# Tail of the second feed-forward product and the final norm: PSUM placement of the last output columns and the adds that consume them

A Trainium2 kernel in raw Bass, reviewed for correctness before it was run.

## The reference

~~~python
import math
import jax, jax.numpy as jnp
from jax import lax
import numpy as np
D_MODEL = 1024
BATCH = 1
SEQ = 256
DEPTH = 1
PLE_DIM = 256
N_DIFF_HEADS = 8
DIFF_HEAD_DIM = 64
DIFF_V_DIM = 2 * DIFF_HEAD_DIM
N_RET_HEADS = 4
RET_KEY_DIM = 128
RET_VAL_DIM = 2 * RET_KEY_DIM
D_FF = 4 * D_MODEL
Q_BLOCK = 128
RET_CHUNK = 128
EPS = 1e-6
DIFF_QK_W = N_DIFF_HEADS * 2 * DIFF_HEAD_DIM
DIFF_V_W = N_DIFF_HEADS * DIFF_V_DIM
RET_QK_W = N_RET_HEADS * RET_KEY_DIM
RET_V_W = N_RET_HEADS * RET_VAL_DIM
IN_SPLITS = (DIFF_QK_W, DIFF_QK_W, DIFF_V_W,
             RET_QK_W, RET_QK_W, RET_V_W, RET_V_W,
             D_MODEL, D_MODEL)
D_IN = sum(IN_SPLITS)
def rms_norm(x, g):
    xf = x.astype(jnp.float32)
    y = xf * lax.rsqrt(jnp.mean(xf * xf, axis=-1, keepdims=True) + EPS)
    return (y * g.astype(jnp.float32)).astype(x.dtype)
def alibi_slopes(n_heads):
    return 2.0 ** (-8.0 * jnp.arange(1, n_heads + 1, dtype=jnp.float32) / n_heads)
def diff_attention(q, k, v, lam):
    B, S, H, _, d = q.shape
    e = v.shape[-1]
    n_blocks = S // Q_BLOCK
    scale = d ** -0.5
    kpos = jnp.arange(S)
    slopes = alibi_slopes(H)[:, None, None, None]
    def block(i):
        start = i * Q_BLOCK
        qb = lax.dynamic_slice_in_dim(q, start, Q_BLOCK, axis=1)
        s = jnp.einsum('bqhcd,bkhcd->bhcqk', qb, k).astype(jnp.float32) * scale
        qpos = start + jnp.arange(Q_BLOCK)
        dist = (qpos[:, None] - kpos[None, :]).astype(jnp.float32)
        logits = jnp.where(dist >= 0, s - slopes * dist, -jnp.inf)
        probs = jax.nn.softmax(logits, axis=-1)
        a = probs[:, :, 0] - lam * probs[:, :, 1]
        return jnp.einsum('bhqk,bkhe->bqhe', a.astype(v.dtype), v)
    out = lax.map(block, jnp.arange(n_blocks))
    return out.transpose(1, 0, 2, 3, 4).reshape(B, S, H, e)
def retention(q, k, v):
    B, S, H, dk = q.shape
    dv = v.shape[-1]
    C = RET_CHUNK
    n_chunks = S // C
    dt = q.dtype
    log_gamma = jnp.log(1.0 - 2.0 ** (-5.0 - jnp.arange(H, dtype=jnp.float32)))
    pos = jnp.arange(C, dtype=jnp.float32)
    rel = pos[:, None] - pos[None, :]
    decay_intra = jnp.where(rel >= 0, jnp.exp(log_gamma[:, None, None] * rel), 0.0).astype(dt)
    q_decay = jnp.exp(log_gamma[None, :] * (pos[:, None] + 1.0)).astype(dt)
    k_decay = jnp.exp(log_gamma[:, None] * (C - 1.0 - pos[None, :])).astype(dt)
    chunk_decay = jnp.exp(log_gamma * C).astype(dt)
    k = k * (dk ** -0.5)
    to_chunks = lambda t: t.reshape(B, n_chunks, C, H, t.shape[-1]).transpose(1, 0, 2, 3, 4)
    qc, kc, vc = to_chunks(q), to_chunks(k), to_chunks(v)
    def step(R, inp):
        qi, ki, vi = inp
        s = jnp.einsum('bnhk,bmhk->bhnm', qi, ki) * decay_intra
        intra = jnp.einsum('bhnm,bmhv->bnhv', s, vi)
        cross = jnp.einsum('bnhk,bhkv->bnhv', qi, R) * q_decay[None, :, :, None]
        R_new = R * chunk_decay[None, :, None, None] + jnp.einsum('bmhk,bmhv,hm->bhkv', ki, vi, k_decay)
        return R_new, intra + cross
    R0 = jnp.zeros((B, H, dk, dv), dt)
    _, out = lax.scan(step, R0, (qc, kc, vc))
    return out.transpose(1, 0, 2, 3, 4).reshape(B, S, H, dv)
def first_inputs(seed: int = 0) -> dict:
    key = jax.random.key(seed)
    ks = jax.random.split(key, 24)
    f32 = jnp.float32
    nrm = lambda k, shape, s: (jax.random.normal(k, shape, f32) * s)
    gain = lambda k, shape: 1.0 + 0.02 * jax.random.normal(k, shape, f32)
    L = DEPTH
    return {
        "x": nrm(ks[0], (BATCH, SEQ, D_MODEL), 1.0),
        "p": nrm(ks[1], (DEPTH, BATCH, SEQ, PLE_DIM), 1.0),
        "g_mix": gain(ks[2], (L, D_MODEL)),
        "w_in": nrm(ks[3], (L, D_MODEL, D_IN), D_MODEL ** -0.5),
        "lam_q1": nrm(ks[4], (L, DIFF_HEAD_DIM), 0.1),
        "lam_k1": nrm(ks[5], (L, DIFF_HEAD_DIM), 0.1),
        "lam_q2": nrm(ks[6], (L, DIFF_HEAD_DIM), 0.1),
        "lam_k2": nrm(ks[7], (L, DIFF_HEAD_DIM), 0.1),
        "g_diff_sub": gain(ks[8], (L, DIFF_V_DIM)),
        "g_ret_sub": gain(ks[9], (L, N_RET_HEADS, RET_VAL_DIM)),
        "w_branch_diff": nrm(ks[10], (L, DIFF_V_W, D_MODEL), DIFF_V_W ** -0.5),
        "w_branch_ret": nrm(ks[11], (L, RET_V_W, D_MODEL), RET_V_W ** -0.5),
        "w_out": nrm(ks[12], (L, D_MODEL, D_MODEL), D_MODEL ** -0.5),
        "g_mlp": gain(ks[13], (L, D_MODEL)),
        "w_ff1": nrm(ks[14], (L, D_MODEL, D_FF), D_MODEL ** -0.5),
        "w_ff2": nrm(ks[15], (L, D_FF, D_MODEL), D_FF ** -0.5),
        "g_ple": gain(ks[16], (L, D_MODEL)),
        "w_ple_gate": nrm(ks[17], (L, D_MODEL, D_MODEL), D_MODEL ** -0.5),
        "w_ple": nrm(ks[18], (L, PLE_DIM, D_MODEL), PLE_DIM ** -0.5),
        "g_final": gain(ks[19], (D_MODEL,)),
    }
def first_block(x, p, g_mix, w_in, lam_q1, lam_k1, lam_q2, lam_k2, g_diff_sub, g_ret_sub,
              w_branch_diff, w_branch_ret, w_out, g_mlp, w_ff1, w_ff2, g_ple, w_ple_gate,
              w_ple, g_final):
    B, S, _ = x.shape
    split_idx = list(np.cumsum(IN_SPLITS)[:-1])
    for i in range(DEPTH):
        h = rms_norm(x, g_mix[i])
        proj = h @ w_in[i]
        qa, ka, va, qr, kr, vr, gr, gate_a, gate_r = jnp.split(proj, split_idx, axis=-1)
        lam_init = 0.8 - 0.6 * math.exp(-0.3 * i)
        lam = (jnp.exp(jnp.sum(lam_q1[i] * lam_k1[i]).astype(jnp.float32))
               - jnp.exp(jnp.sum(lam_q2[i] * lam_k2[i]).astype(jnp.float32)) + lam_init)
        qa = qa.reshape(B, S, N_DIFF_HEADS, 2, DIFF_HEAD_DIM)
        ka = ka.reshape(B, S, N_DIFF_HEADS, 2, DIFF_HEAD_DIM)
        va = va.reshape(B, S, N_DIFF_HEADS, DIFF_V_DIM)
        ya = diff_attention(qa, ka, va, lam)
        ya = (rms_norm(ya, g_diff_sub[i]) * (1.0 - lam_init)).reshape(B, S, DIFF_V_W)
        qr = qr.reshape(B, S, N_RET_HEADS, RET_KEY_DIM)
        kr = kr.reshape(B, S, N_RET_HEADS, RET_KEY_DIM)
        vr = vr.reshape(B, S, N_RET_HEADS, RET_VAL_DIM)
        yr = rms_norm(retention(qr, kr, vr), g_ret_sub[i]).reshape(B, S, RET_V_W)
        yr = jax.nn.silu(gr) * yr
        mixed = (jax.nn.sigmoid(gate_a) * (ya @ w_branch_diff[i])
                 + jax.nn.sigmoid(gate_r) * (yr @ w_branch_ret[i]))
        x = x + mixed @ w_out[i]
        h2 = rms_norm(x, g_mlp[i])
        x = x + jnp.square(jax.nn.relu(h2 @ w_ff1[i])) @ w_ff2[i]
        gate_p = jax.nn.sigmoid(rms_norm(x, g_ple[i]) @ w_ple_gate[i])
        x = x + gate_p * (p[i] @ w_ple[i])
    return rms_norm(x, g_final)
D_MIX = D_MODEL
MLA_HEADS = 8
MLA_NOPE = 64
MLA_ROPE = 32
MLA_V = 64
MLA_Q_RANK = 384
MLA_KV_RANK = 256
ROPE_BASE = 10000.0
MOBA_HEADS = 8
MOBA_HEAD_DIM = 64
MOBA_BLOCK = 256
MOBA_TOPK = 3
D_FF_2 = 2816
FFN_RES = 0.5
NEG_INF = -1e30
IN_SPLITS_2 = (MLA_Q_RANK, MLA_KV_RANK, MLA_ROPE,
             MOBA_HEADS * MOBA_HEAD_DIM, MOBA_HEADS * MOBA_HEAD_DIM, MOBA_HEADS * MOBA_HEAD_DIM)
D_IN_2 = sum(IN_SPLITS_2)
D_CAT = MLA_HEADS * MLA_V + MOBA_HEADS * MOBA_HEAD_DIM
def rms_norm_2(x, g):
    xf = x.astype(jnp.float32)
    y = xf * lax.rsqrt(jnp.mean(xf * xf, axis=-1, keepdims=True) + EPS)
    return (y * g.astype(jnp.float32)).astype(x.dtype)
def swiglu(x, w_gate, w_up, w_down):
    return (jax.nn.silu(x @ w_gate) * (x @ w_up)) @ w_down
def apply_rope(x, pos):
    r = x.shape[-1]
    half = r // 2
    inv = jnp.power(ROPE_BASE, -jnp.arange(half, dtype=jnp.float32) * 2.0 / r)
    ang = pos.astype(jnp.float32)[:, :, None, None] * inv
    cos, sin = jnp.cos(ang), jnp.sin(ang)
    xf = x.astype(jnp.float32)
    x1, x2 = xf[..., :half], xf[..., half:]
    out = jnp.concatenate([x1 * cos - x2 * sin, x1 * sin + x2 * cos], axis=-1)
    return out.astype(x.dtype)
def alibi_slopes_2(n_heads):
    return jnp.exp2(-8.0 * jnp.arange(1, n_heads + 1, dtype=jnp.float32) / n_heads)
def mla_attention(c_q, c_kv, k_rope, pos, q_norm, w_uq, kv_norm, w_ukv):
    B, S, _ = c_q.shape
    H = MLA_HEADS
    q = (rms_norm_2(c_q, q_norm) @ w_uq).reshape(B, S, H, MLA_NOPE + MLA_ROPE)
    q = jnp.concatenate([q[..., :MLA_NOPE], apply_rope(q[..., MLA_NOPE:], pos)], axis=-1)
    kv = (rms_norm_2(c_kv, kv_norm) @ w_ukv).reshape(B, S, H, MLA_NOPE + MLA_V)
    k_nope, v = kv[..., :MLA_NOPE], kv[..., MLA_NOPE:]
    k_r = apply_rope(k_rope[:, :, None, :], pos)
    k = jnp.concatenate([k_nope, jnp.broadcast_to(k_r, (B, S, H, MLA_ROPE))], axis=-1)
    scale = (MLA_NOPE + MLA_ROPE) ** -0.5
    key_idx = jnp.arange(S)
    def one_block(start):
        qb = lax.dynamic_slice_in_dim(q, start, Q_BLOCK, axis=1)
        s = jnp.einsum('bqhd,bkhd->bhqk', qb, k).astype(jnp.float32) * scale
        q_idx = start + jnp.arange(Q_BLOCK)
        s = jnp.where(key_idx[None, :] <= q_idx[:, None], s, NEG_INF)
        p = jax.nn.softmax(s, axis=-1).astype(v.dtype)
        return jnp.einsum('bhqk,bkhd->bqhd', p, v)
    out = lax.map(one_block, jnp.arange(0, S, Q_BLOCK))
    return jnp.moveaxis(out, 0, 1).reshape(B, S, H * MLA_V)
def moba_attention(q, k, v, pos):
    B, S, H, D = q.shape
    L = MOBA_BLOCK
    NB = -(-S // L)
    pad = NB * L - S
    kp = jnp.pad(k, ((0, 0), (0, pad), (0, 0), (0, 0)))
    vp = jnp.pad(v, ((0, 0), (0, pad), (0, 0), (0, 0)))
    pp = jnp.pad(pos, ((0, 0), (0, pad)))
    k_sel = min(MOBA_TOPK, NB)
    scale = D ** -0.5
    slopes = alibi_slopes_2(H)
    kb = kp.reshape(B, NB, L, H, D)
    k_mean = jnp.mean(kb.astype(jnp.float32), axis=2).astype(k.dtype)
    kb_h = kb.transpose(0, 3, 1, 2, 4)
    vb_h = vp.reshape(B, NB, L, H, D).transpose(0, 3, 1, 2, 4)
    pos_b = pp.reshape(B, NB, L)
    bi = jnp.arange(B)[:, None, None, None]
    hi = jnp.arange(H)[None, :, None, None]
    def one_block(start):
        qb = lax.dynamic_slice_in_dim(q, start, Q_BLOCK, axis=1)
        pq = lax.dynamic_slice_in_dim(pos, start, Q_BLOCK, axis=1)
        own = start // L
        gate = jnp.einsum('bqhd,bnhd->bhqn', qb, k_mean).astype(jnp.float32)
        gate = jnp.where((jnp.arange(NB) < own)[None, None, None, :], gate, NEG_INF)
        _, idx = lax.top_k(gate, k_sel)
        valid = jnp.arange(k_sel) < own
        kg = kb_h[bi, hi, idx]
        vg = vb_h[bi, hi, idx]
        pg = pos_b[bi, idx]
        dist_sel = jnp.abs(pq[:, None, :, None, None] - pg).astype(jnp.float32)
        s_sel = jnp.einsum('bqhd,bhqkld->bhqkl', qb, kg).astype(jnp.float32) * scale
        s_sel = s_sel - slopes[None, :, None, None, None] * dist_sel
        s_sel = jnp.where(valid[None, None, None, :, None], s_sel, NEG_INF)
        k_own = lax.dynamic_slice_in_dim(kp, own * L, L, axis=1)
        v_own = lax.dynamic_slice_in_dim(vp, own * L, L, axis=1)
        p_own_pos = lax.dynamic_slice_in_dim(pp, own * L, L, axis=1)
        dist_own = jnp.abs(pq[:, None, :, None] - p_own_pos[:, None, None, :]).astype(jnp.float32)
        s_own = jnp.einsum('bqhd,blhd->bhql', qb, k_own).astype(jnp.float32) * scale
        s_own = s_own - slopes[None, :, None, None] * dist_own
        causal = (own * L + jnp.arange(L))[None, :] <= (start + jnp.arange(Q_BLOCK))[:, None]
        s_own = jnp.where(causal[None, None], s_own, NEG_INF)
        s = jnp.concatenate([s_sel.reshape(B, H, Q_BLOCK, k_sel * L), s_own], axis=-1)
        p = jax.nn.softmax(s, axis=-1).astype(v.dtype)
        p_sel = p[..., :k_sel * L].reshape(B, H, Q_BLOCK, k_sel, L)
        p_o = p[..., k_sel * L:]
        return (jnp.einsum('bhqkl,bhqkld->bqhd', p_sel, vg)
                + jnp.einsum('bhql,blhd->bqhd', p_o, v_own))
    out = lax.map(one_block, jnp.arange(0, S, Q_BLOCK))
    return jnp.moveaxis(out, 0, 1).reshape(B, S, H * D)
def second_inputs(seed: int = 0) -> dict:
    key = jax.random.key(seed)
    ks = jax.random.split(key, 20)
    def dense(k, fan_in, fan_out):
        return jax.random.normal(k, (DEPTH, fan_in, fan_out), jnp.float32) * fan_in ** -0.5
    def gain(k, n):
        return 1.0 + 0.02 * jax.random.normal(k, (DEPTH, n), jnp.float32)
    x = jax.random.normal(ks[0], (BATCH, SEQ, D_MODEL), jnp.float32)
    positions = jnp.broadcast_to(jnp.arange(SEQ, dtype=jnp.int32)[None, :], (BATCH, SEQ))
    return {
        "x": x,
        "positions": positions,
        "ffn1_norm": gain(ks[1], D_MODEL),
        "ffn1_w_gate": dense(ks[2], D_MODEL, D_FF_2),
        "ffn1_w_up": dense(ks[3], D_MODEL, D_FF_2),
        "ffn1_w_down": dense(ks[4], D_FF_2, D_MODEL),
        "mix_norm": gain(ks[5], D_MODEL),
        "w_in": dense(ks[6], D_MODEL, D_IN_2),
        "mla_q_norm": gain(ks[7], MLA_Q_RANK),
        "mla_w_uq": dense(ks[8], MLA_Q_RANK, MLA_HEADS * (MLA_NOPE + MLA_ROPE)),
        "mla_kv_norm": gain(ks[9], MLA_KV_RANK),
        "mla_w_ukv": dense(ks[10], MLA_KV_RANK, MLA_HEADS * (MLA_NOPE + MLA_V)),
        "w_out": dense(ks[11], D_CAT, D_MODEL),
        "ffn2_norm": gain(ks[12], D_MODEL),
        "ffn2_w_gate": dense(ks[13], D_MODEL, D_FF_2),
        "ffn2_w_up": dense(ks[14], D_MODEL, D_FF_2),
        "ffn2_w_down": dense(ks[15], D_FF_2, D_MODEL),
        "final_norm": 1.0 + 0.02 * jax.random.normal(ks[16], (D_MODEL,), jnp.float32),
    }
def second_block(x, positions, ffn1_norm, ffn1_w_gate, ffn1_w_up, ffn1_w_down, mix_norm, w_in,
              mla_q_norm, mla_w_uq, mla_kv_norm, mla_w_ukv, w_out, ffn2_norm, ffn2_w_gate,
              ffn2_w_up, ffn2_w_down, final_norm):
    B, S, _ = x.shape
    cuts = np.cumsum(IN_SPLITS_2)[:-1].tolist()
    for l in range(DEPTH):
        x = x + FFN_RES * swiglu(rms_norm_2(x, ffn1_norm[l]), ffn1_w_gate[l], ffn1_w_up[l], ffn1_w_down[l])
        u = rms_norm_2(x, mix_norm[l]) @ w_in[l]
        c_q, c_kv, k_rope, mq, mk, mv = jnp.split(u, cuts, axis=-1)
        a_out = mla_attention(c_q, c_kv, k_rope, positions, mla_q_norm[l], mla_w_uq[l],
                              mla_kv_norm[l], mla_w_ukv[l])
        shp = (B, S, MOBA_HEADS, MOBA_HEAD_DIM)
        b_out = moba_attention(mq.reshape(shp), mk.reshape(shp), mv.reshape(shp), positions)
        x = x + jnp.concatenate([a_out, b_out], axis=-1) @ w_out[l]
        x = x + FFN_RES * swiglu(rms_norm_2(x, ffn2_norm[l]), ffn2_w_gate[l], ffn2_w_up[l], ffn2_w_down[l])
    return rms_norm_2(x, final_norm)
def setup_inputs(seed=0):
    out = dict(first_inputs(seed))
    for name, value in second_inputs(seed + 1).items():
        if name != "x":
            out[name + "_2"] = value
    return out
def reference(
    x, p, g_mix, w_in, lam_q1, lam_k1, lam_q2, lam_k2, g_diff_sub, g_ret_sub, w_branch_diff,
    w_branch_ret, w_out, g_mlp, w_ff1, w_ff2, g_ple, w_ple_gate, w_ple, g_final, positions_2,
    ffn1_norm_2, ffn1_w_gate_2, ffn1_w_up_2, ffn1_w_down_2, mix_norm_2, w_in_2, mla_q_norm_2,
    mla_w_uq_2, mla_kv_norm_2, mla_w_ukv_2, w_out_2, ffn2_norm_2, ffn2_w_gate_2, ffn2_w_up_2,
    ffn2_w_down_2, final_norm_2,
):
    x = first_block(
        x, p, g_mix, w_in, lam_q1, lam_k1, lam_q2, lam_k2, g_diff_sub, g_ret_sub, w_branch_diff,
        w_branch_ret, w_out, g_mlp, w_ff1, w_ff2, g_ple, w_ple_gate, w_ple, g_final,
    )
    return second_block(
        x, positions_2, ffn1_norm_2, ffn1_w_gate_2, ffn1_w_up_2, ffn1_w_down_2, mix_norm_2,
        w_in_2, mla_q_norm_2, mla_w_uq_2, mla_kv_norm_2, mla_w_ukv_2, w_out_2, ffn2_norm_2,
        ffn2_w_gate_2, ffn2_w_up_2, ffn2_w_down_2, final_norm_2,
    )
_drawn_inputs = setup_inputs
def setup_inputs(seed=0):
    import zlib
    import numpy as np
    out = dict(_drawn_inputs(seed))
    spreads = {}
    factors = {'g_mix': 2.747,
     'lam_k1': 4.012,
     'lam_q2': 4.191,
     'g_diff_sub': 6.138,
     'g_ret_sub': 8.0,
     'g_mlp': 3.106,
     'g_ple': 200.0,
     'ffn1_norm_2': 6.52,
     'mix_norm_2': 6.453,
     'mla_q_norm_2': 8.0,
     'mla_kv_norm_2': 8.0,
     'ffn2_norm_2': 7.572,
     'final_norm_2': 20.45}
    for name, (base, spread) in spreads.items():
        noise = np.random.default_rng([zlib.crc32(name.encode()), seed]).standard_normal(out[name].shape)
        drawn = base * np.exp(spread * noise) if base else spread * noise
        out[name] = __import__('jax').numpy.asarray(drawn.astype(out[name].dtype))
    for name, factor in factors.items():
        out[name] = (out[name] * factor).astype(out[name].dtype)
    return out
~~~

## The kernel before

This version failed with a data race:

~~~text
PsumBankConflict: PSUM bank conflict (core 0): DVE READ(bank3) and the earlier PE WRITE(bank3) both use PSUM bank 3, partitions 0-31, and nothing orders them: the earlier instruction is PE instruction #4600 and engine DVE is only synchronized with PE instructions through #4588. Two engines may not access one 2048-byte PSUM bank within the same 32-partition quadrant at the same time, reads included and whether or not their bytes overlap (here partitions 0-127 on PE and 0-127 on DVE): the bank is one single-ported RAM per partition and the hardware does not arbitrate. On trn2 the NEFF runs to completion and NRT reports TRAINIUM_NC_ERROR_TYPE_PSUM_COLLISION (NRT_EXEC_COMPLETED_WITH_ERR, code 1004), a colliding read can return corrupted data and a colliding Activation or DVE write is mostly dropped; measured for every pairing of a PE write, an Activation read or write and a DVE read or write in one block, clean across quadrants and across banks. Order the two with a semaphore wait, or put them on different banks. (neuron-cc's scheduler fences such pairs, in a pass concourse does not run; Tile serializes the accesses to each PSUM bank.)
Prior Instruction I-5656 :  PE Matmult out=[dt.float32@bank3_set+256:[[512, 128], [1, 256]]] in=[dt.float32r@w_hi3_85_set+1792:[[2048, 128], [1, 256]], dt.float32r@fT_lo_126_set+384:[[1024, 128], [1, 128]]] start_tensor_calc=False stop_tensor_calc=True tile_size=(128, 128) tile_position=(0, 0)  update:S[last_half]++1
[cut]
~~~

Parts that the change does not touch are left out, as marked.

~~~python
import math
from contextlib import ExitStack
import numpy as np
import concourse.bass as bass
from concourse import mybir
P = 128
D, TB, SEQ = 1024, 2, 256
KT = D // P
EPS = 1e-6
BIG = 1e30
RAW_SLOTS, HI_SLOTS = 6, 4
UNIT = 2048
HALF = 512
LINE = 2048
WARM = (7, 4)
CUT = 640
DH, DHD = 8, 64
RH, RK, RV = 4, 128, 256
DFF = 4096
LAM_INIT = 0.8 - 0.6 * math.exp(-0.3 * 0)
IN_CB = 16
FF2 = 2816
SUB = 256
LAST = ((0, HALF), (HALF, HALF + SUB), (HALF + SUB, D))
MH, NOPE, ROPE, MV = 8, 64, 32, 64
QR, KVR = 384, 256
BH, BD = 8, 64
MQ = NOPE + ROPE
UNITS = [("in", 32), ("bd", 4), ("br", 4), ("out", 4), ("ff", 32), ("pl", 1), ("pg", 4),
# ... lines 30 to 34 left out
N_UNITS = _n
# ... lines 36 to 39 left out
ACC = {name: n for n, name in enumerate(["bd", "br", "out", "ff", "pg", "f1", "o2", "f2"])}
NORMS = ["mix", "mlp", "ple", "mid", "ffn1", "mix2", "ffn2", "final"]
NORM_X = {"mlp": "out", "ple": "ff", "mid": "pg", "mix2": "f1", "ffn2": "o2", "final": "f2"}
SQ = {item: n for n, item in enumerate(
# ... lines 44 to 95 left out
WB, SM = work_batches(), score_maps()
SRC = {name: 4 * n for n, name in enumerate(["ya", "m", "final"])}
GAIN = {"c": 32, "final": 48}
X_SUM = {"mlp": "out", "ple": "ff", "ffn1": "pg", "mix2": "f1", "ffn2": "o2"}
X_HALF = {name: TB * n for n, name in enumerate(X_SUM)}
COLUMN = {"mix": 0, "mlp": 32, "ple": 40, "ffn1": 48, "mid": 56, "mix2": 64, "ffn2": 72, "yr": 80}
BLOCKS = 4
SOFT = {("d", h, c): 2 * h + c for h in range(DH) for c in range(2)}
# ... lines 104 to 115 left out
def two_blocks(nc, x_d, p_d, g_mix, w_in, lam_q1, lam_k1, lam_q2, lam_k2, g_diff, g_ret, w_bd, w_br, w_out,
# ... lines 117 to 120 left out
    ALU, ACT = mybir.AluOpType, mybir.ActivationFunctionType
# ... lines 122 to 166 left out
            out.append(sb(name, shape, dt[0] if dt else f32, start))
            start += -(-4 * int(np.prod(shape[1:])) // 32) * 32
        assert start <= nc.sbuf_usable_end, (name, start)
        return out
    qaT, kaT, va, qrT, krT, vr, gr, ga, yr, sT0, sT1 = lay(
        arena, ("qaT", [P, DH, SEQ]), ("kaT", [P, DH, SEQ]), ("va", [P, TB, D]), ("qrT", [P, RH, SEQ]),
        ("krT", [P, RH, SEQ]), ("vr", [P, TB, D]), ("gr", [P, TB, D]), ("ga", [P, TB, D]),
        ("yr", [P, TB, D]), ("sT0", [P, 384]), ("sT1", [P, 384]))
    (gg,) = lay(arena, ("gg", [P, TB, D]))
    qk_tm = lay(named["yr"], ("qk_tm0", [P, TB, HALF]), ("qk_tm1", [P, TB, HALF]))
    lam_v, lam_w = lay(named["ga"], ("lam_v", [P, 4, DHD]), ("lam_w", [P, 2, DHD]))
    L, aT0, aT1, bias0, bias1 = lay(named["hB_hi"], ("L", [P, 4, 384]), ("aT0", [P, 384]), ("aT1", [P, 384]),
                                    ("bias0", [P, 384]), ("bias1", [P, 384]))
    decay0, decay1 = lay(named["bias1"] + 4 * 384, ("decay0", [P, 384]), ("decay1", [P, 384]))
    aT, bias, decay, sT = [aT0, aT1], [bias0, bias1], [decay0, decay1], [sT0, sT1]
    fT0, fT1, act_r, act_f, pl_s, sg, pT0, pT1, p_sb, gain_mid = lay(
        arena, ("fT_hi", [P, 4, SEQ], f32r), ("fT_lo", [P, 4, SEQ], f32r), ("act_r", [P, TB, HALF]),
        ("act_f", [P, TB, HALF]), ("pl_s", [P, TB, D]), ("sg", [P, TB, D]),
        ("pT_hi", [P, 2, SEQ], f32r), ("pT_lo", [P, 2, SEQ], f32r), ("p_sb", [P, TB, 256]), ("gain_mid", [P, D]))
    fT, pT = [fT0, fT1], [pT0, pT1]
    (mix_t,) = lay(named["va"], ("mix_t", [P, TB, D]))
    (mq_tm, mk_tm, mv, mqT, mkT, cq, ckv, q_tm, k_tm, v_tm, qT, kT, pos_k, posdist, kr) = lay(
        arena, ("mq_tm", [P, TB, 512]), ("mk_tm", [P, TB, 512]), ("mv", [P, TB, 512]), ("mqT", [P, 4, SEQ]),
        ("mkT", [P, 4, SEQ]), ("cq", [P, TB, QR]), ("ckv", [P, TB, KVR + ROPE]),
        ("q_tm", [P, TB, MH, MQ]), ("k_tm", [P, TB, MH, MQ]), ("v_tm", [P, TB, MH, MV]),
        ("qT", [MQ, MH, SEQ]), ("kT", [MQ, MH, SEQ]), ("pos_k", [P, SEQ]), ("posdist", [P, 384]),
        ("kr", [P, TB, ROPE]))
    (cT0,), (cT1,) = (lay(named[where], (name, [P, 5, SEQ], f32r)) for where, name in (("qT", "cT_hi"), ("kT", "cT_lo")))
    cT = [cT0, cT1]
    (rope_t, rot_t) = lay(named["kr"] + 4 * TB * ROPE, ("rope_t", [P, TB, ROPE]), ("rot_t", [P, TB, MH, ROPE]))
    cos2, sin2, ang, turns_ = lay(named["rot_t"] + 4 * TB * MH * ROPE, ("cos2", [P, TB, ROPE]), ("sin2", [P, TB, ROPE]),
                                  ("ang", [P, TB, 16]), ("turns_", [P, TB, 16]))
    pos_ki, pos_qi, pos_q, freq = lay(named["turns_"] + 4 * TB * 16, ("pos_ki", [P, SEQ], i32), ("pos_qi", [P, TB], i32),
                                      ("pos_q", [P, TB]), ("freq", [P, 16]))
    (xg,) = lay(named["qT"], ("xg", [P, TB, D]))
    ctx = ExitStack()
    bank = [ctx.enter_context(nc.psum_tensor(f"bank{i}", [P, HALF], f32)) for i in range(8)]
    acc = lambda tb, c: bank[2 * tb + c]
    proj = lambda cb, tb: bank[2 * (cb % 2) + tb]
    up = lambda tb, i=1: bank[4 + tb if i else tb]
    score = lambda name: bank[4 + SM[name] % 2]
    work = lambda name: bank[6 + WB[name] % 2]
    sems = {}
    def sem(name):
        sems[name] = ctx.enter_context(nc.semaphore(name))
        return sems[name]
    raw_in = [sem(f"raw_in{s}") for s in range(RAW_SLOTS)]
    first_in = [sem(f"first_in{n}") for n in range(6)]
    zeros_ready = sem("zeros_ready")
    first_hi, first_lo = sem("first_hi"), sem("first_lo")
    nhalf_ready, act_warm = sem("nhalf_ready"), sem("act_warm")
    hi_ready = sem("hi_ready")
    lo_ready = sem("lo_ready")
    unit_used = sem("unit_used")
    x_in = [sem(f"x_in{n}") for n in range(4)]
    p_in, ident_in, mask_in, lam_in, gd_in = (sem(n) for n in ("p_in", "ident_in", "mask_in", "lam_in", "gd_in"))
    gain_in, mid_in = sem("gain_in"), sem("mid_in")
    g_in = [sem(f"g_in{n}") for n in range(3)]
    g_zero, g_turned, g_ready = sem("g_zero"), sem("g_turned"), sem("g_ready")
    half_sum, norm_lo = sem("half_sum"), sem("norm_lo")
    rs2_ready = sem("rs2_ready")
    decay_in, pos_in = [sem("decay_in0"), sem("decay_in1")], sem("pos_in")
    square_sum = sem("square_sum")
    rstd_ready = sem("rstd_ready")
    mid_ready = sem("mid_ready")
    src_ready = sem("src_ready")
    work_done = sem("work_done")
    work_out = [sem("work_out0"), sem("work_out1")]
    split_hi = sem("split_hi")
    proj_done, proj_out = sem("proj_done"), sem("proj_out")
    acc_done, acc_out = sem("acc_done"), sem("acc_out")
    up_done, act_ready, up_out = sem("up_done"), sem("act_ready"), sem("up_out")
    score_done, score_out = sem("score_done"), sem("score_out")
    bias_ready = sem("bias_ready")
    exp_ready = sem("exp_ready")
    comb_ready = sem("comb_ready")
    ysq, rsq = sem("ysq"), sem("rsq")
    ystd, rstd_r, cstd = sem("ystd"), sem("rstd_r"), sem("cstd")
    gates_ready = sem("gates_ready")
    yr_src = sem("yr_src")
    lam_prod, lam_exp = sem("lam_prod"), sem("lam_exp")
    pl_done, pl_out, pg_sig = sem("pl_done"), sem("pl_out"), sem("pg_sig")
    csq, c_src = sem("csq"), sem("c_src")
    pos_ready, ang_ready, trig_ready = sem("pos_ready"), sem("ang_ready"), sem("trig_ready")
    rot_ready, kr_ready = sem("rot_ready"), sem("kr_ready")
# ... lines 252 to 254 left out
    vec_step, pool_step = sem("vec_step"), sem("pool_step")
    last_half, half_added, half_squared = sem("last_half"), sem("half_added"), sem("half_squared")
    x_gain, mean_part, mean_ready, scaled = (sem(n) for n in ("x_gain", "mean_part", "mean_ready", "scaled"))
    out_done = sem("out_done")
# ... lines 259 to 262 left out
    def _(sp):
        def load(u, pieces, turns=0):
            if u >= RAW_SLOTS:
                sp.wait_ge(unit_used, u - RAW_SLOTS + 1 + 12 * turns)
            for dst, w in pieces:
                sp.dma_start(dst, w).then_inc(raw_in[u % RAW_SLOTS], 16)
        def narrow(u, w, kt0, n, c0, cols, turns=0):
            view = unit_view(raw[u % RAW_SLOTS], n, cols)
            h = -(-n // 2)
            load(u, [(view[:, a:b, :], w[(kt0 + a) * P:(kt0 + b) * P, bass.ds(c0, cols)]
                      .rearrange("(t p) n -> p t n", p=P)) for a, b in ((0, h), (h, n))], turns)
        def wide(u, w, row0, turns=0):
            view = unit_view(raw[u % RAW_SLOTS], 2, D)
            load(u, [(view[:, j, :], w[bass.ds(row0 + j * P, P), :]) for j in range(2)], turns)
        def gate_up(u, w_g, w_u, kt0, c0, turns=0):
            view = unit_view(raw[u % RAW_SLOTS], 4, 2 * SUB)
            load(u, [(view[:, :, s * SUB:(s + 1) * SUB], w[kt0 * P:(kt0 + 4) * P, bass.ds(c0, SUB)]
                      .rearrange("(t p) n -> p t n", p=P)) for s, w in enumerate((w_g, w_u))], turns)
        def load_x(tb, c):
# ... lines 282 to 335 left out
        gated(U0["f1"], w_g1, w_u1, w_d1)
        for n, (c0, cols) in enumerate(IN2):
            for j in range(2):
                narrow(U0["in2"] + 2 * n + j, w_in2, 4 * j, 4, c0, cols)
        for j in range(2):
            narrow(U0["uq"] + j, w_uq, 0, 3, j * QR, QR)
# ... lines 342 to 364 left out
    def rotate(engine, link, v, out, t, cos, sin):
# ... lines 366 to 368 left out
        link(engine.tensor_tensor(out, v, cos, ALU.mult))
        return engine.tensor_tensor(out, out, t, ALU.add)
    @block.tensor
    def _(pe):
# ... lines 373 to 378 left out
        def products(outs, h, kt0, n, tb, u, cols, first, last, du=0, t0=0, operand=None):
            if u > 1:
                pe.wait_ge(lo_ready, u + 1 + du)
            for t in range(t0, n):
                if operand:
                    block_ready((operand, tb, (kt0 + t) // BLOCKS), (kt0 + t) % BLOCKS)
                if u == 0 and tb == 0 and t < 3:
                    pe.wait_ge(first_lo, t + 1)
                elif u == 1 and tb == 0 and t < 2:
# ... lines 388 to 443 left out
        def apply_weights(name, a, v, cols):
# ... lines 445 to 447 left out
            pe.matmul(b[:, cols:2 * cols], a[:, P:2 * P], v[0], start=True, stop=False)
            pe.matmul(b[:, cols:2 * cols], a[:, 2 * P:384], v[1], start=False, stop=True).then_inc(work_done, 1)
        def diff_turn(h):
            pe.wait_ge(comb_ready, h + 1)
# ... lines 452 to 473 left out
        def gain_turn(n):
            pe.transpose(bank[4][:, 32 * n:32 * n + 32], g_rows[n][0:32, :], ident[0:32, 0:32]).then_inc(g_turned, 1)
        def warm_up(n):
            for _ in range(n):
# ... lines 478 to 483 left out
        for cb in range(IN_CB):
# ... lines 485 to 487 left out
            if cb == 0:
# ... lines 489 to 494 left out
                mix_turn(0, 1)
                products(sums[1], hA, 0, 2, 1, 0, HALF, True, False, operand="mix")
                mix_turn(1, 1)
                products(sums[1], hA, 0, 4, 1, 0, HALF, False, False, t0=2, operand="mix").then_inc(unit_used, 1)
                products(sums[0], hA, 4, 4, 0, 1, HALF, False, True, operand="mix").then_inc(proj_done, 1)
                products(sums[1], hA, 4, 4, 1, 1, HALF, False, True, operand="mix").then_inc(unit_used, 1)
            else:
                for j in range(2):
                    for tb in range(TB):
                        mm = products([proj(cb, tb)[:, :]], hA, 4 * j, 4, tb, u + j, HALF, j == 0, j == 1)
                        if j and tb == 0:
                            mm.then_inc(proj_done, 1)
                    mm.then_inc(unit_used, 1)
# ... lines 508 to 538 left out
        def unit(h, u0, j, tb, operand):
            return products([acc(tb, c)[:, :] for c in range(2)], h, 2 * j, 2, tb, u0 + j, D, j == 0, j == 3,
                            operand=operand if operand in COLUMN else None)
        def square_product(name, h, u0, operand, before=None, steps=()):
            steps = dict(steps)
            for tb in range(TB):
                acc_free(name, tb)
                for j in range(4):
                    if j % 2 == 0 and operand not in COLUMN:
                        turned((operand, tb, j // 2))
                    if j == 0 and before:
                        before(tb)
                    mm = unit(h, u0, j, tb, operand)
# ... lines 552 to 561 left out
        square_product("bd", hB, U0["bd"], "ya",
                       steps={(0, 1): lambda: src_turn("ya", 1), (1, 1): lambda: yr_turn(0)})
        square_product("br", hA, U0["br"], "yr", steps={(0, 1): lambda: yr_turn(1), (1, 2): lambda: src_turn("m", 0)})
        square_product("out", hB, U0["out"], "m",
                       steps={(0, 2): lambda: src_turn("m", 1), (1, 2): lambda: src_turn("mlp", 0)})
        def ff_up0(u0, norm):
            out = [up(0, 0)[:, :]]
            products(out, hA, 0, 4, 0, u0, HALF, True, False, operand=norm)
            turn_rows(norm, x, 1, (0,))
            products(out, hA, 4, 2, 0, u0 + 1, HALF, False, False, operand=norm)
            turn_rows(norm, x, 1, (1,))
            products(out, hA, 4, 4, 0, u0 + 1, HALF, False, True, t0=2, operand=norm).then_inc(up_done, 1)
            narrow_block(up(1, 0)[:, :], norm, u0, 1, HALF)
        def ff_turn(name, i, done, cols, di=0, blocks=range(TB)):
# ... lines 576 to 578 left out
        def ff_up(u, name, i, steps, cols, du=0, di=0):
            for j in range(2):
                for tb in range(TB):
                    if j == 0 and i > 1:
                        pe.wait_ge(up_out, 2 * steps - 1 + tb + 2 * di)
                    mm = products([up(tb)[:, :]], hA, 4 * j, 4, tb, u + j, HALF, j == 0, j == 1, du)
                    if j and tb == 0:
                        mm.then_inc(up_done, 1)
                mm.then_inc(unit_used, 1)
# ... lines 588 to 592 left out
        turn(("p",), [p_sb[:, tb, k * P:(k + 1) * P] for k in range(2) for tb in range(TB)])
        def relu_step(i, r=0, start=False):
            v = U0["ff"] + 2 + 4 * (i - 1)
            ff_up(v, "ff", i, i, HALF, 12 * r, 3 * r)
            for j in range(2):
                for tb in range(TB):
                    if j == 0:
                        turned(("ff", i - 1, tb), 3 * r)
                    if start and j == 0:
                        acc_free("ff", tb)
                        pe.wait_ge(up_out, 2)
                    mm = products([acc(tb, c)[:, :] for c in range(2)], fT, 2 * j, 2, tb, v + 2 + j, D,
                                  start and j == 0, False, 12 * r)
                mm.then_inc(unit_used, 1)
        relu_step(1, start=True)
# ... lines 608 to 612 left out
        def ple_product(tb):
            if tb:
                pe.wait_ge(pl_out, 1)
            turned(("p",))
            mm = products([bank[4 + c][:, :] for c in range(2)], pT, 0, 2, tb, U0["pl"], D, True, True)
            mm.then_inc(unit_used if tb else pl_done, 1)
        ple_product(0)
        for tb in range(TB):
            turned(("ff", last, tb))
            for j in range(2):
                mm = products([acc(tb, c)[:, :] for c in range(2)], fT, 2 * j, 2, tb, u + 30 + j, D, False, j == 1)
                if tb:
                    mm.then_inc(unit_used, 1)
            if tb == 0:
                mm.then_inc(acc_done, 1)
        src_turn("ple", 0)
        ple_product(1)
        square_product("pg", hB, U0["pg"], "ple",
                       before=lambda tb: tb and pe.wait_ge(pl_out, 2),
                       steps={(0, 1): lambda: src_turn("ple", 1), (1, 1): lambda: src_turn("ffn1", 0)})
        def gated(name, norm, base):
            u, n = U0[name], FF2 // SUB
            ff_up0(u, norm)
            def down(v, i, tb, r=0, first=False, last=False):
                turned((name, i, tb), 4 * r)
                return products([acc(tb, c)[:, :] for c in range(2)], fT, 2 * (i % 2), 2, tb, v, D, first, last,
                                12 * r)
            def step(i, r=0):
                v = u + 2 + 3 * (i - 1)
                ff_up(v, name, i, base + i, SUB, 12 * r, 4 * r)
                for tb in range(TB):
                    if i == 1:
                        acc_free(name, tb)
                        pe.wait_ge(up_out, 2 * base + 2)
                    mm = down(v + 2, i - 1, tb, r, i == 1)
                mm.then_inc(unit_used, 1)
            step(1)
            with pe.Fori(0, 2) as r:
                for i in range(2, 6):
                    step(i, r)
            v, i = u + 2 + 3 * (n - 2), n - 1
            pe.wait_ge(up_out, 2 * (base + i))
            narrow_block(up(0)[:, :], None, v, 0, HALF, lambda: ff_turn(name, i - 1, 2 * (base + i), SUB))\
                .then_inc(up_done, 1)
            narrow_block(up(1)[:, :], None, v, 1, HALF, lambda: ff_turn(name, i, 2 * (base + n), SUB, blocks=(0,)))
            down(v + 2, i - 1, 0)
            ff_turn(name, i, 2 * (base + n), SUB, blocks=(1,))
            down(v + 3, i, 0, last=True).then_inc(acc_done, 1)
            if name == "f1":
                down(v + 2, i - 1, 1).then_inc(unit_used, 1)
                src_turn("mix2", 0)
                down(v + 3, i, 1, last=True).then_inc(unit_used, 1)
            else:
                turned((name, i - 1, 1))
                turned((name, i, 1))
                pe.wait_ge(lo_ready, v + 4)
                for c0, c1 in LAST:
                    out = acc(1, c0 // HALF)[:, c0 % HALF:c0 % HALF + c1 - c0]
                    for w, k0 in ((v + 2, 2 * ((i - 1) % 2)), (v + 3, 2 * (i % 2))):
                        for t in range(2):
                            todo = product([out], fT, k0 + t, 1, w, t * D + c0)
                            for m, (o, a, b) in enumerate(todo):
                                mm = pe.matmul(o, a, b, start=False, stop=(w, t, m) == (v + 3, 1, 2),
                                               skip_group_check=c0 > HALF)
                    mm.then_inc(last_half, 1)
        gated("f1", "ffn1", DFF // HALF)
        def head_scores(kind, h):
            if kind == "b":
                half = slice(h % 2 * BD, h % 2 * BD + BD)
                scores(("b", h), mqT[half], mkT[half], h // 2)
            else:
                scores(("l", h), qT, kT, h)
        def pair(kind, j, beside):
            for h in (2 * j, 2 * j + 1):
                m = SOFT[kind, h]
                pe.wait_ge(exp_ready, m + 1)
                turn((kind + "a", h), [L[:, m % 4, b * P:(b + 1) * P] for b in range(3)])
                if 2 * j + 2 < BH:
                    head_scores(kind, h + 2)
            if beside:
                beside()
            name = (kind + "v", j)
            b = work(name)
            work_free(WB[name])
            for h in (2 * j, 2 * j + 1):
                turned((kind + "a", h))
                v = [mv[:, tb, h * BD:(h + 1) * BD] if kind == "b" else v_tm[:, tb, h, :] for tb in range(TB)]
                a, c = aT[h % 2], h % 2 * 2 * BD
                pe.matmul(b[:, c:c + BD], a[:, 0:P], v[0], start=True, stop=True)
                pe.matmul(b[:, c + BD:c + 2 * BD], a[:, P:2 * P], v[0], start=True, stop=False)
                mm = pe.matmul(b[:, c + BD:c + 2 * BD], a[:, 2 * P:384], v[1], start=False, stop=True)
            mm.then_inc(work_done, 1)
        for n, (_, cols) in enumerate(IN2):
            cb, u = CB_IN2 + n, U0["in2"] + 2 * n
            if n >= 2:
                pe.wait_ge(proj_out, 2 * cb - 2)
            if n == 0:
                pe.wait_ge(acc_out, 2 * ACC["f1"] + 1)
                narrow_block(proj(cb, 0)[:, :], "mix2", u, 0, cols, lambda: src_turn("mix2", 1))\
                    .then_inc(proj_done, 1)
                pe.wait_ge(acc_out, 2 * ACC["f1"] + 2)
                narrow_block(proj(cb, 1)[:, :], "mix2", u, 1, cols)
            else:
                for j in range(2):
                    for tb in range(TB):
                        mm = products([proj(cb, tb)[:, 0:cols]], hA, 4 * j, 4, tb, u + j, cols, j == 0, j == 1)
                        if j and tb == 0:
                            mm.then_inc(proj_done, 1)
                    mm.then_inc(unit_used, 1)
# ... lines 722 to 738 left out
        def keys_values(tb):
            pe.wait_ge(proj_out, 2 * CB_UKV)
            turned(("ckv",))
            mm = products([acc(tb, c)[:, :] for c in range(2)], [t[:, 3:5, :] for t in cT], 0, 2, tb, U0["ukv"], D,
                          True, True)
            mm.then_inc(unit_used if tb else proj_done, 1)
        def turn_heads(buf):
            for j in range(MH // 2):
                for n, (h, tb) in enumerate((h, tb) for h in (2 * j, 2 * j + 1) for tb in range(TB)):
                    mm = pe.transpose(bank[j][0:MQ, n * P:(n + 1) * P], buf[:, tb, h, :], ident)
                mm.then_inc(heads_done, 1)
        def turn_queries():
# ... lines 751 to 758 left out
        def output(n, tb, t0=0, t1=2):
            if n == 0:
                pe.wait_ge(proj_out, 2 * CB_UKV + 1 + tb)
            if n % 2 == 0:
                turned(("cat", tb, 1 - n // 2))
            return products([acc(tb, c)[:, :] for c in range(2)], hA, 2 * O2_ROWS[n], t1, tb, U0["o2"] + n, D,
                            n == 0, n == 3, t0=t0)
        def output_step(n, tb):
# ... lines 767 to 775 left out
        pe.wait_ge(proj_out, 2 * (CB_IN2 + 5))
        for j, beside in enumerate((lambda: keys_values(0), lambda: keys_values(1), turn_queries, turn_keys)):
            pair("b", j, beside)
        for copied in heads_out:
# ... lines 780 to 785 left out
        output_step(0, 0)
        for j, beside in enumerate((lambda: output_step(0, 1), lambda: output_step(1, 0), lambda: output(1, 1, t1=1),
                                    None)):
            pair("l", j, beside)
# ... lines 790 to 800 left out
    def _(act):
# ... lines 802 to 811 left out
        def split(name, di=0):
            act.wait_ge(work_done, WB[name] + 1 + 2 * di)
            (dst, _), b = rows_of(name)
            if name[0] not in COLUMN:
                act.activation(dst, b, ACT.Copy).then_inc(split_hi, 1)
                return
            c0 = COLUMN[name[0]] + BLOCKS * name[2]
            act.wait_ge(g_ready, 1 if name[0] == "mix" else 2)
            for n in range(BLOCKS):
                act.activation(dst[:, n, :], b[:, n, :], ACT.Copy, scale=g_col[:, c0 + n:c0 + n + 1]).then_inc(split_hi, 1)
        def split_rows(name, tb):
            for h in range(2):
# ... lines 824 to 845 left out
        def proj_copy(cb):
            dst = [(qk_tm[cb % 2], 0)] * 4 + [(va, 0), (va, HALF)] + [(qk_tm[cb % 2], 0)] * 2
            dst += [(b, c) for b in (vr, gr, ga, gg) for c in (0, HALF)]
            buf, c0 = dst[cb]
            for tb in range(TB):
                proj_ready(cb, tb, U0["in"] + 2 * cb + 1)
# ... lines 852 to 1147 left out
        def last_square(n):
            c0, c1 = LAST[n]
            act.wait_ge(half_added, n + 1)
            act.wait_ge(square_sum, SQ["final", 0] + 1)
            act.activation(junk[:, c0:c1], x[:, 1, c0:c1], ACT.Square, accum_out=ss2[:, n:n + 1]).then_inc(half_squared, 1)
        last_square(0)
        act.wait_ge(x_gain, 2)
# ... lines 1155 to 1163 left out
    def _(vec):
# ... lines 1165 to 1199 left out
        def x_add(name, tb, scale):
            sums_ready(name, tb)
            for c in range(2):
                xs = x[:, tb, c * HALF:(c + 1) * HALF]
                vec.scalar_tensor_tensor(out=xs, in0=acc(tb, c)[:, :], scalar=scale, in1=xs,
                                         op0=ALU.mult, op1=ALU.add).then_inc(acc_out if c else half_sum, 1)
        def logits(name, b, scale):
            m = SOFT[name]
# ... lines 1208 to 1249 left out
        vec.wait_ge(g_turned, 1)
        vec.tensor_copy(g_col[:, 0:32], bank[4][:, 0:32]).then_inc(g_ready, 1)
        first_piece(0)
        vec.wait_ge(g_ready, 1)
# ... lines 1254 to 1328 left out
        def gate(name, tb, g, dst):
            sums_ready(name, tb)
            for c in range(2):
                cols = slice(c * HALF, (c + 1) * HALF)
                t = vec.tensor_tensor(dst[:, tb, cols], acc(tb, c)[:, :], g[:, tb, cols], ALU.mult)
            t.then_inc(acc_out, 1)
        vec.wait_ge(proj_out, 2 * IN_CB)
        def mix(tb):
            gate("br", tb, gg, mix_t)
            vec.wait_ge(acc_out, 2 * ACC["br"] + tb + 1)
            for c in range(2):
                cols = slice(c * HALF, (c + 1) * HALF)
                vec.tensor_tensor(src[:, tb, cols], src[:, tb, cols], mix_t[:, tb, cols], ALU.add)\
                   .then_inc(src_ready, 1)
        vec.wait_ge(gates_ready, 2)
# ... lines 1344 to 1399 left out
        def mid(tb):
            vec.wait_ge(pg_sig, tb + 1)
            for c in range(2):
                cols = slice(c * HALF, (c + 1) * HALF)
                link(vec.tensor_tensor(sg[:, tb, cols], sg[:, tb, cols], pl_s[:, tb, cols], ALU.mult))
                vec.tensor_tensor(x[:, tb, cols], x[:, tb, cols], sg[:, tb, cols], ALU.add)\
                   .then_inc(acc_out if c else half_sum, 1)
        def mid_norm(tb):
# ... lines 1408 to 1438 left out
                lo(v + 4, 12 * r)
                for tb in range(TB):
                    multiply(i, tb, r)
                lo(v + 5, 12 * r)
            step(1)
            with vec.Fori(0, 2) as r:
                for i in range(2, 6):
                    step(i, r)
            v, i = u + 2 + 3 * (n - 2), n - 1
            for tb in range(TB):
                split((name, i - 1, tb))
            lo(v + 3)
            multiply(i, 0)
            split((name, i, 0))
            lo(v + 4)
            multiply(i, 1)
            split((name, i, 1))
            lo(v + 5)
            if norm_out == "final":
                final_norm()
            else:
                x_add(name, 0, 0.5)
                split_rows(norm_out, 0)
                x_add(name, 1, 0.5)
                split_rows(norm_out, 1)
                lo(v + 6)
        def final_norm():
            def add(tb, c):
                xs = x[:, tb, c * HALF:(c + 1) * HALF]
                return vec.scalar_tensor_tensor(out=xs, in0=acc(tb, c)[:, :], scalar=0.5, in1=xs, op0=ALU.mult, op1=ALU.add)
            def by_gain(tb, c):
                cols = slice(c * HALF, (c + 1) * HALF)
                vec.tensor_tensor(xg[:, tb, cols], x[:, tb, cols], gain[:, cols], ALU.mult).then_inc(x_gain, 1)
            sums_ready("f2", 0)
            add(0, 0)
            add(0, 1).then_inc(acc_out, 1)
            vec.wait_ge(gain_in, GAIN["final"])
            vec.wait_ge(acc_out, 2 * ACC["f2"] + 1)
            for c in range(2):
                by_gain(0, c)
            for n, (c0, c1) in enumerate(LAST):
                vec.wait_ge(last_half, n + 1)
                xs = x[:, 1, c0:c1]
                vec.scalar_tensor_tensor(out=xs, in0=acc(1, c0 // HALF)[:, c0 % HALF:c0 % HALF + c1 - c0], scalar=0.5,
                                         in1=xs, op0=ALU.mult, op1=ALU.add).then_inc(half_added, 1)
                if n:
                    vec.wait_ge(half_squared, n)
                    part = vec.tensor_scalar(ss2[:, 4:5], ss2[:, 0:1], 1.0 / D, EPS, ALU.mult, ALU.add) if n == 1 else \
                        vec.scalar_tensor_tensor(out=ss2[:, 5:6], in0=ss2[:, 1:2], scalar=1.0 / D, in1=ss2[:, 4:5],
                                                 op0=ALU.mult, op1=ALU.add)
                    part.then_inc(mean_part, 1)
                vec.wait_ge(half_added, n + 1)
                vec.tensor_tensor(xg[:, 1, c0:c1], xs, gain[:, c0:c1], ALU.mult).then_inc(x_gain, 1)
            n = SQ["final", 1]
            vec.wait_ge(half_squared, len(LAST))
            vec.wait_ge(mean_part, 2)
            vec.scalar_tensor_tensor(out=ms[:, n:n + 1], in0=ss2[:, 2:3], scalar=1.0 / D, in1=ss2[:, 5:6],
                                     op0=ALU.mult, op1=ALU.add).then_inc(mean_ready, 1)
            vec.wait_ge(x_gain, 2 + len(LAST))
            vec.wait_ge(rstd_ready, n + 1)
            vec.tensor_scalar(src[:, 1, 0:CUT], xg[:, 1, 0:CUT], rs[:, n:n + 1], None, ALU.mult).then_inc(src_ready, 1)
        gated("f1", "ffn1", DFF // HALF, "mix2")
        def positions():
            vec.wait_ge(pos_in, 64)
            link(vec.tensor_copy(pos_k[:, :], pos_ki[:, :]))
            link(vec.tensor_copy(pos_q[:, :], pos_qi[:, :]))
            vec.tensor_scalar(posdist[:, 0:P], pos_k[:, 0:P], pos_q[:, 0:1], None, ALU.subtract)
            link(vec.tensor_scalar(posdist[:, P:384], pos_k[:, :], pos_q[:, 1:2], None, ALU.subtract))
            link(vec.scalar_tensor_tensor(out=posdist[:, :], in0=posdist[:, :], scalar=-1.0, in1=posdist[:, :],
                                          op0=ALU.mult, op1=ALU.min))
            vec.tensor_tensor(posdist[:, :], posdist[:, :], mask, ALU.add).then_inc(pos_ready, 1)
            for tb in range(TB):
                link(vec.tensor_scalar(ang[:, tb, :], freq[:, :], pos_q[:, tb:tb + 1], None, ALU.mult))
            link(vec.tensor_scalar(turns_[:, :, :], ang[:, :, :], 1 / (2 * math.pi), None, ALU.mult))
            link(vec.tensor_scalar(turns_[:, :, :], turns_[:, :, :], 1.5 * 2 ** 23, None, ALU.add))
            link(vec.tensor_scalar(turns_[:, :, :], turns_[:, :, :], -1.5 * 2 ** 23, None, ALU.add))
            part1 = 6.28125
            part2 = float(np.float32(round((2 * math.pi - part1) * 2 ** 21) / 2 ** 21))
            for part in (part1, part2, 2 * math.pi - part1 - part2):
                link(vec.scalar_tensor_tensor(out=ang[:, :, :], in0=turns_[:, :, :], scalar=-part, in1=ang[:, :, :],
                                              op0=ALU.mult, op1=ALU.add))
            edge = float(np.nextafter(np.float32(math.pi), np.float32(0)))
            link(vec.tensor_scalar(sin2[:, :, 16:32], ang[:, :, :], edge, -edge, ALU.min, ALU.max))
            link(vec.scalar_tensor_tensor(out=cos2[:, :, 0:16], in0=sin2[:, :, 16:32], scalar=-1.0,
                                          in1=sin2[:, :, 16:32], op0=ALU.mult, op1=ALU.min))
            vec.tensor_scalar(cos2[:, :, 0:16], cos2[:, :, 0:16], math.pi / 2, None, ALU.add).then_inc(ang_ready, 1)
        def trig_pairs():
            vec.wait_ge(trig_ready, 2)
# ... lines 1527 to 1537 left out
        def pair_y(kind, j):
# ... lines 1539 to 1541 left out
            vec.wait_ge(work_done, n + 1)
            c0 = (2 * j + (MH if kind == "b" else 0)) * BD
            vec.tensor_tensor(src[:, :, c0:c0 + 2 * BD].rearrange("p t (h c) -> p h t c", c=BD),
                              work((kind + "v", j))[:, 0:4 * BD].rearrange("p (h t c) -> p h t c", h=2, t=TB),
                              rsm[:, m:m + 2, :].unsqueeze(3).to_broadcast([P, 2, TB, BD]), ALU.mult)\
# ... lines 1547 to 1553 left out
        def heads_copy(first, buf):
            for j in (0, 2):
                vec.wait_ge(heads_done, first + j + 1)
                vec.tensor_copy(buf[:, 2 * j:2 * j + 2, :], bank[j][0:MQ, :].rearrange("p (h t) -> p h t", t=SEQ))\
                   .then_inc(heads_out[0], 1)
        def turned_copy(name, dst):
# ... lines 1560 to 1571 left out
        for tb in range(TB):
            for n, (buf, c0, cols) in enumerate(((cq, 0, QR), (ckv, QR, KVR))):
                vec.tensor_tensor(buf[:, tb, 0:cols], buf[:, tb, 0:cols], gain[:, c0:c0 + cols], ALU.mult)\
                   .then_inc(c_src, 1)
        lo(U0["in2"] + 6)
# ... lines 1577 to 1591 left out
        lo(U0["ukv"])
        pair("b", 0, False)
        pair_y("b", 0)
        pair("b", 1, False)
        pair_y("b", 1)
        pair("b", 2, False)
        heads_copy(0, qT)
        pair_y("b", 2)
# ... lines 1600 to 1624 left out
    def _(pool):
# ... lines 1626 to 1630 left out
        def load_gain(name, *parts):
            c0 = 0
            for g in parts:
                n = g.shape[-1]
                pool.dma_start(gain[:, c0:c0 + n], g.partition_broadcast(P)).then_inc(gain_in, 16)
                c0 += n
        def inverse_rms(s, m, r, width):
            link(pool.tensor_scalar(m, s, 1.0 / width, EPS, ALU.mult, ALU.add))
            return pool.tensor_tensor(r, m, nhalf[:, 0:r.shape[-1]], ALU.pow)
        def rstd(name):
# ... lines 1641 to 1727 left out
_INS = ["x", "p", "g_mix", "w_in", "lam_q1", "lam_k1", "lam_q2", "lam_k2", "g_diff_sub", "g_ret_sub",
# ... lines 1729 to 1747 left out
def kernel(**inputs):
# ... lines 1749 to 1759 left out
    d = {n: nc.dram_tensor(n, a.shape, mybir.dt.from_np(a.dtype), kind="ExternalInput").ap() for n, a in arrays.items()}
    out = nc.dram_tensor("out", (SEQ, D), mybir.dt.float32, kind="ExternalOutput").ap()
# ... lines 1762 to 1766 left out
~~~

## The change

The last row block of the final down projection is finished in three column pieces, so that the residual add, the square and the gain multiply of one piece overlap the matmuls of the next. The third piece now collects its last two k-groups in bank 6 as a fresh accumulation group, so that the PE no longer writes bank 3 while the Vector engine reads it. The partial sum already in bank 3 for those columns is added to `x` together with the second piece, and the bank 6 remainder is added afterwards.

~~~diff
--- before.py
+++ after.py
@@ -205,8 +205,9 @@
     proj = lambda cb, tb: bank[2 * (cb % 2) + tb]
     up = lambda tb, i=1: bank[4 + tb if i else tb]
     score = lambda name: bank[4 + SM[name] % 2]
     work = lambda name: bank[6 + WB[name] % 2]
+    last_sum = lambda c0: bank[6] if c0 > HALF else acc(1, c0 // HALF)
     sems = {}
     def sem(name):
         sems[name] = ctx.enter_context(nc.semaphore(name))
         return sems[name]
@@ -666,15 +667,15 @@
                 turned((name, i - 1, 1))
                 turned((name, i, 1))
                 pe.wait_ge(lo_ready, v + 4)
                 for c0, c1 in LAST:
-                    out = acc(1, c0 // HALF)[:, c0 % HALF:c0 % HALF + c1 - c0]
+                    out = last_sum(c0)[:, 0:c1 - c0]
                     for w, k0 in ((v + 2, 2 * ((i - 1) % 2)), (v + 3, 2 * (i % 2))):
                         for t in range(2):
                             todo = product([out], fT, k0 + t, 1, w, t * D + c0)
                             for m, (o, a, b) in enumerate(todo):
-                                mm = pe.matmul(o, a, b, start=False, stop=(w, t, m) == (v + 3, 1, 2),
-                                               skip_group_check=c0 > HALF)
+                                mm = pe.matmul(o, a, b, start=c0 > HALF and (w, t, m) == (v + 2, 0, 0),
+                                               stop=(w, t, m) == (v + 3, 1, 2))
                     mm.then_inc(last_half, 1)
         gated("f1", "ffn1", DFF // HALF)
         def head_scores(kind, h):
             if kind == "b":
@@ -1477,11 +1478,11 @@
             for c in range(2):
                 by_gain(0, c)
             for n, (c0, c1) in enumerate(LAST):
                 vec.wait_ge(last_half, n + 1)
-                xs = x[:, 1, c0:c1]
-                vec.scalar_tensor_tensor(out=xs, in0=acc(1, c0 // HALF)[:, c0 % HALF:c0 % HALF + c1 - c0], scalar=0.5,
-                                         in1=xs, op0=ALU.mult, op1=ALU.add).then_inc(half_added, 1)
+                xs, end = x[:, 1, c0:c1], D if n == 1 else c1
+                vec.scalar_tensor_tensor(out=x[:, 1, c0:end], in0=last_sum(c0)[:, 0:end - c0], scalar=0.5,
+                                         in1=x[:, 1, c0:end], op0=ALU.mult, op1=ALU.add).then_inc(half_added, 1)
                 if n:
                     vec.wait_ge(half_squared, n)
                     part = vec.tensor_scalar(ss2[:, 4:5], ss2[:, 0:1], 1.0 / D, EPS, ALU.mult, ALU.add) if n == 1 else \
                         vec.scalar_tensor_tensor(out=ss2[:, 5:6], in0=ss2[:, 1:2], scalar=1.0 / D, in1=ss2[:, 4:5],
~~~

## The check

The check is the build for the chip, then a run in the instruction-level simulator with its race detector on. The run must end, and the outputs must be finite and agree with the reference within bounds. The ways it can end:

A. it passes
B. a data race: two accesses to the same memory (SBUF, PSUM or DRAM) that nothing orders, a PSUM bank conflict among them
C. a semaphore race: a wait that different increments can meet, or an increment or clear that is not ordered with a wait and can change what the wait sees
D. deadlock or hang: instructions wait on each other for ever, whether the build finds the cycle, the simulator stops, or the run times out
E. NaN or inf turns up in an output or on the way
F. wrong values: finite, but they differ from the reference by more than the check allows
G. a read of memory that was never written or still holds another tile's data, or an access out of bounds
H. the build refuses the kernel: no space, an operand or instruction that the hardware rules do not allow, or a check of the builder such as low-precision accumulation
I. the chip stops the program with an error

## The review, before the run

**Bank 3, the old conflict.** `last_sum(512)` is `acc(1, 1)`, bank 3. `last_sum(768)` is bank 6. After the second `last_half` increment the PE never writes bank 3 again. DVE reads it behind `vec.wait_ge(last_half, 2)`, so that conflict is closed. Bank 2 is read behind `last_half` 1 while the PE writes bank 3.

**Bank 6 reuse.** Banks 6 and 7 are the `work` banks, last filled by the f2 transposes.
- `down(v + 3, i, 0, last=True)` waits `turned((name, i, 0))`. The tail then waits `turned((name, i - 1, 1))` and `turned((name, i, 1))`.
- `fT_hi` and `fT_lo` must be complete before the PE uses them, so these waits should cover both engines' reads of either bank. The body of `turned` is hidden, which leaves a small doubt.

**Accumulation.**
- For the third piece `start` is true only at `(v + 2, 0, 0)`, and 11 matmuls follow with `start=False`. Stop falls on `(v + 3, 1, 2)`. One output gives three products per k-tile, so m runs 0 to 2.
- The `start` clears the written-bits of bank 6 only.
- Bank 3 columns 256:512 keep the sum of groups 0 to 8. Groups 9 and 10 go to bank 6.
- At n = 1, DVE reads `last_sum(512)[:, 0:512]` into `x[:, 1, 512:1024]`. At n = 2 it adds `bank[6][:, 0:256]` into 768:1024. Each group is counted once and each is scaled by 0.5.
- Columns 256:512 never get their own stop. The old `skip_group_check` suggests that a stop closes the whole bank's group, and the Trainium skill's PSUM page allows a synchronised read in mid-group. Small risk.

**x, same engine.** The n = 2 add reads columns 768:1024 that the n = 1 add wrote. `vec.wait_ge(half_added, 2)` lies between them, so this is ordered. ACT's `last_square(1)` reads only 512:768 while DVE rewrites 768:1024. `last_square(2)` waits for `half_added` 3.

**Counts.** `last_half` 3, `half_added` 3, `half_squared` 3, `x_gain` 2 + 3 and `mean_part` 2 all match their waits. No new cycle appears. The numerics gain only one fp32 rounding.

**Least trusted place: `ss2[:, 4:5]` in the loop over `LAST`.** The earlier run stopped at the n = 1 PSUM read, so everything DVE does after it in this loop is unproven.
- At n = 1, `part` writes `ss2[:, 4:5]` and raises `mean_part` to 1. At n = 2, `part` reads `in1=ss2[:, 4:5]`.
- Between the two, DVE waits on `half_added` ≥ 2, `last_half` ≥ 3 and `half_squared` ≥ 2.
- `half_added` 2 comes from the add issued before the first `part`. `last_half` comes from the PE. `half_squared` 2 comes from `last_square(1)`, which itself waits only for `half_added` 2.
- None of these shows that the first `part` has finished. The only wait on `mean_part` is `vec.wait_ge(mean_part, 2)`, placed after the second `part`.

The rest of the kernel never relies on program order for such a dependency. It wraps dependent ops in `link(...)`, it waits on its own `half_added` and `x_gain`, and it waits on `mean_part` although one DVE op stands between. The Trainium skill's VectorE page says that order and the drain do not make a same-engine read-after-write safe. It also reports that one intervening op removed the stale read on silicon, and here two stand between (the `xg` multiply and the n = 2 add). A detector that goes by semaphores would still report it, while the values would probably be right. A `mean_part` ≥ 1 wait before the second `part` would close it.

Other tail buffers: `junk` pieces are disjoint and wait on `square_sum`. The final scale of `xg[:, 1, 0:CUT]` waits for `x_gain` 5 and for `rstd_ready`.

Chances: A 38, B 48, C 2, D 2, E 1, F 4, G 2, H 2, I 1.

Forecast: B.

## The result

The version failed with a data race.

~~~text
RaceCondition: Single-core race (core 0)
READ(ss2_69) without proper synchronization with prior op WRITE(ss2_69) which is DVE instruction #769, but this READ is only synchronized with DVE instructions through #768.
Prior Instruction I-8347 : DVE TensorScalarPtr wait:S[half_squared]>=1 out=[dt.float32@ss2_69_set+4:[[8, 128], [1, 1]]] in=[dt.float32@ss2_69_set:[[8, 128], [1, 1]], 0.0009765625, 0.000001] op0=AluOpType.mult reverse0=False op1=AluOpType.add reverse1=False apply_transpose=False is_tensor_scalar_addr=False is_scalar_tensor_tensor=False is_tensor_tensor_scan=False negate_second_output=False  update:S[mean_part]++1
Current Instruction I-8353 : DVE TensorScalarPtr wait:S[half_squared]>=2 out=[dt.float32@ss2_69_set+5:[[8, 128], [1, 1]]] in=[dt.float32@ss2_69_set+1:[[8, 128], [1, 1]], 0.0009765625, dt.float32@ss2_69_set+4:[[8, 128], [1, 1]]] op0=AluOpType.mult reverse0=False op1=AluOpType.add reverse1=False apply_transpose=False is_tensor_scalar_addr=False is_scalar_tensor_tensor=True is_tensor_tensor_scan=False negate_second_output=False  update:S[mean_part]++1
~~~

## The repair

A later version passed the same check. Against the failing version:

~~~diff
--- before.py
+++ after.py
@@ -1478,18 +1478,20 @@
             for c in range(2):
                 by_gain(0, c)
             for n, (c0, c1) in enumerate(LAST):
                 vec.wait_ge(last_half, n + 1)
                 xs, end = x[:, 1, c0:c1], D if n == 1 else c1
                 vec.scalar_tensor_tensor(out=x[:, 1, c0:end], in0=last_sum(c0)[:, 0:end - c0], scalar=0.5,
                                          in1=x[:, 1, c0:end], op0=ALU.mult, op1=ALU.add).then_inc(half_added, 1)
                 if n:
                     vec.wait_ge(half_squared, n)
+                    if n == 2:
+                        vec.wait_ge(mean_part, 1)
                     part = vec.tensor_scalar(ss2[:, 4:5], ss2[:, 0:1], 1.0 / D, EPS, ALU.mult, ALU.add) if n == 1 else \
                         vec.scalar_tensor_tensor(out=ss2[:, 5:6], in0=ss2[:, 1:2], scalar=1.0 / D, in1=ss2[:, 4:5],
                                                  op0=ALU.mult, op1=ALU.add)
                     part.then_inc(mean_part, 1)
                 vec.wait_ge(half_added, n + 1)
                 vec.tensor_tensor(xg[:, 1, c0:c1], xs, gain[:, c0:c1], ALU.mult).then_inc(x_gain, 1)
             n = SQ["final", 1]
             vec.wait_ge(half_squared, len(LAST))
             vec.wait_ge(mean_part, 2)
~~~

## Why

The fault is a same-engine read-after-write on `ss2[:, 4:5]` inside the loop `for n, (c0, c1) in enumerate(LAST)` of `final_norm`.

At n = 1 the Vector engine issues `part = vec.tensor_scalar(ss2[:, 4:5], ss2[:, 0:1], 1.0 / D, EPS, ALU.mult, ALU.add)`, which raises `mean_part` to 1. At n = 2 it issues the `scalar_tensor_tensor` with `in0=ss2[:, 1:2]` and `in1=ss2[:, 4:5]`.

The tool names exactly this pair. I-8347 waits for `half_squared` >= 1 and writes `ss2_69_set+4`. I-8353 waits for `half_squared` >= 2 and reads `ss2_69_set+4`.

The waits that DVE passes between the two are these:
- `vec.wait_ge(half_added, n + 1)` with n = 1 needs 2. The second increment comes from the n = 1 add, which is issued before the first `part`.
- `vec.wait_ge(last_half, n + 1)` with n = 2 needs 3, and the PE raises it.
- `vec.wait_ge(half_squared, n)` with n = 2 needs 2. The second increment belongs to ACT's square of the second piece, by the pattern of `last_square`. That square waits for `half_added` >= 2 and for the `square_sum` count that `last_square(0)` had already waited for; `half_squared` >= 1, on which the first `part` waits, comes after that count, so it proves nothing about the first `part`.

Every path back to DVE therefore ends at the n = 1 add or before it. That add is the DVE instruction printed directly before the first `part`. This fits the message: the write is #769, and the read is "only synchronized with DVE instructions through #768".

The only visible wait on `mean_part` is `vec.wait_ge(mean_part, 2)`. It stands after the loop, so it orders the read of `ss2[:, 5:6]` but comes too late for `ss2[:, 4:5]`.

The change under review did not create this. The two `part` instructions are context lines in its diff. The earlier run stopped on a DVE read of bank 3 against PE #4600, with DVE synchronized through PE #4588. One column piece is 2 × 2 × 3 = 12 matmuls, and 4600 − 4588 = 12. PE #4600 closes the third piece, since it carries `update:S[last_half]++1` and writes `bank3_set+256`. The read was therefore the n = 1 add, which comes before either `part`. Moving the third piece to bank 6 let the simulator run on to the n = 2 `part`, where the older fault was waiting.

In the repair, `vec.wait_ge(mean_part, 1)` removes the fault. In the visible code `mean_part` is raised only by the two `part` instructions. The second of them stands behind the wait, so only completion of the first can meet the value 1. This cures the ordering itself, because the increment is attached to the instruction that writes the data.

The guard `if n == 2:` is needed as well. At n = 1 the wait would stand before the very instruction that raises the semaphore, so DVE would wait for ever (not run). The rest of the repair diff is unchanged context. The `last_sum` lines and the bank 6 accumulation group were not touched, and the later version passed with no other difference from the failing one.

The message does not settle whether the value read would have been stale. It shows only that nothing orders the pair.

## On a chip

It may do no visible harm, but nothing guarantees that. The Trainium skill's VectorE page says that program order and the drain do not make a same-engine read-after-write safe, yet in its measurements one intervening DVE operation removed the stale read, and here the n = 1 `xg` multiply and the n = 2 add stand between. No chip run of this kernel is shown, and a stale `ss2[:, 4:5]` would give a wrong mean square, and so a wrong scale, for the last row block.

## The review in hindsight

The review forecast B and named the exact pair that the tool reports. The deciding step was to note that "everything DVE does after it in this loop is unproven", and then to trace each wait between the two `part` instructions back to the DVE instruction it vouches for. It found that `half_added` 2 and `half_squared` 2 both reach back only to the n = 1 add, and it proposed the wait that the repair uses.

It also judged the bank 3, bank 6 and `x` accesses to be ordered, with a small doubt left on bank 6, and the run agrees as far as it goes. The simulator got past both PSUM reads, and the later version passed with those lines unchanged. The worry about columns 256:512 having no stop of their own came to nothing.

One real flaw is the sentence "The rest of the kernel never relies on program order for such a dependency". Much of the kernel is left out of the listing, so that could not be checked. The visible uses of `link(...)` and of DVE waits on its own semaphores carry a weaker statement, and the argument did not need the stronger one. A smaller slip is that `last_square(1)` "itself waits only for `half_added` 2": it also waits on `square_sum`, but for a count met before the first `part`, so the conclusion stands.

## What to carry to other kernels

When a change removes the first reported race, review the code after the old stopping point, on the same engine first, as if it were new, because the run that stopped there did not check it. For each read of a value that the same engine wrote, list the waits between the two and trace each back to the last instruction it proves complete. A wait that leads through another engine back to an instruction before the write proves nothing about the write. Check also that a semaphore counting several partial results is waited on before each partial result is used, not only after the last one.
